# A change to a kernel

A Trainium2 kernel in raw Bass. Each change is traced through the code before it is run; then its result is given, and at the end why.

## The inputs

From the reference program:

~~~python
D_MODEL = 1024
BATCH = 1
SEQ = 256
DEPTH = 2
DEC_BATCH = 8
DEC_SEQ = 16
PAST_LEN = 256
CHUNK = 64
MIX_WIDTH = D_MODEL
CONV_CH = 512
CONV_K = 31
POOL_CH = MIX_WIDTH - CONV_CH
POOL_WINDOWS = (2, 4, 8, 16)
POOL_GROUPS = 4
POOL_GC = POOL_CH // POOL_GROUPS
POOL_HIST = 15
D_FF = 2816
N_EXPERTS = 8
TOP_K = 2
EXPERT_FF = 2816
N_DENSE = (DEPTH + 1) // 2
N_MOE = DEPTH // 2
EPS = 1e-6
kernel_name = 'hybrid_conv_pool_stream_step'
_drawn_inputs = setup_inputs
def setup_inputs(seed: int = 0) -> dict:
    key = jax.random.key(seed)
    ks = jax.random.split(key, 24)
    f32 = jnp.float32
    def nrm(k, shape, s):
        return s * jax.random.normal(k, shape, f32)
    return {
        'x_prompt': nrm(ks[0], (BATCH, SEQ, D_MODEL), 1.0),
        'x_sample': nrm(ks[1], (DEC_BATCH, DEC_SEQ, D_MODEL), 1.0),
        'state_conv': nrm(ks[2], (DEPTH, DEC_BATCH, CONV_K - 1, CONV_CH), 0.5),
        'state_pool': nrm(ks[3], (DEPTH, DEC_BATCH, POOL_HIST, POOL_CH), 1.0),
        'norm_mix': 1.0 + nrm(ks[4], (DEPTH, D_MODEL), 0.05),
        'w_in': nrm(ks[5], (DEPTH, D_MODEL, 2 * CONV_CH + POOL_CH), D_MODEL ** -0.5),
        'conv_w': nrm(ks[6], (DEPTH, CONV_K, CONV_CH), CONV_K ** -0.5),
        'conv_b': nrm(ks[7], (DEPTH, CONV_CH), 0.02),
        'conv_ln_g': 1.0 + nrm(ks[8], (DEPTH, CONV_CH), 0.05),
        'conv_ln_b': nrm(ks[9], (DEPTH, CONV_CH), 0.02),
        'pool_w': nrm(ks[10], (DEPTH, POOL_GROUPS, POOL_GC, POOL_GC), POOL_GC ** -0.5),
        'pool_scale': 1.0 + nrm(ks[11], (DEPTH, POOL_CH), 0.1),
        'w_out': nrm(ks[12], (DEPTH, MIX_WIDTH, D_MODEL), MIX_WIDTH ** -0.5),
        'norm_ffn': 1.0 + nrm(ks[13], (DEPTH, D_MODEL), 0.05),
        'dense_w_gate': nrm(ks[14], (N_DENSE, D_MODEL, D_FF), D_MODEL ** -0.5),
        'dense_w_up': nrm(ks[15], (N_DENSE, D_MODEL, D_FF), D_MODEL ** -0.5),
        'dense_w_down': nrm(ks[16], (N_DENSE, D_FF, D_MODEL), D_FF ** -0.5),
        'router_w': nrm(ks[17], (N_MOE, D_MODEL, N_EXPERTS), D_MODEL ** -0.5),
        'router_b': nrm(ks[18], (N_MOE, N_EXPERTS), 0.01),
        'moe_w_gate': nrm(ks[19], (N_MOE, N_EXPERTS, D_MODEL, EXPERT_FF), D_MODEL ** -0.5),
        'moe_w_up': nrm(ks[20], (N_MOE, N_EXPERTS, D_MODEL, EXPERT_FF), D_MODEL ** -0.5),
        'moe_w_down': nrm(ks[21], (N_MOE, N_EXPERTS, EXPERT_FF, D_MODEL), EXPERT_FF ** -0.5),
        'norm_final': 1.0 + nrm(ks[22], (D_MODEL,), 0.05),
    }
def setup_inputs(seed=0):
    import zlib
    import numpy as np
    out = dict(_drawn_inputs(seed))
    spreads = {}
    factors = {}
    for name, (base, spread) in spreads.items():
        noise = np.random.default_rng([zlib.crc32(name.encode()), seed]).standard_normal(out[name].shape)
        drawn = base * np.exp(spread * noise) if base else spread * noise
        out[name] = __import__('jax').numpy.asarray(drawn.astype(out[name].dtype))
    for name, factor in factors.items():
        out[name] = (out[name] * factor).astype(out[name].dtype)
    return out
~~~

## The kernel

This version passes the check below. Parts that the changes do not touch are left out, as marked.

~~~python
from contextlib import ExitStack
import numpy as np
import concourse.bass as bass
from concourse import mybir
F32 = mybir.dt.float32
F32R = mybir.dt.float32r
I32 = mybir.dt.int32
ALU = mybir.AluOpType
ACT = mybir.ActivationFunctionType
AXX = mybir.AxisListType.X
P = 128
D = 1024
KD = D // P
SEQ = 256
NSEQ, DSEQ = 8, 16
TOK = SEQ + NSEQ * DSEQ
NTB = TOK // P
CH = 512
NCB = CH // P
TAPS = 31
# ... lines 21 to 24 left out
NF = FF // FT
NE = 8
EPS = 1e-6
LAYERS = 2
TILE = 2048
CSEG = CHIST + DSEQ
CEXT = CHIST + SEQ + NSEQ * CSEG
# ... lines 32 to 45 stand in the diff
PST_BUF = [0, 1, 1]
Z_BANK = [0, 1, 6, 7]
# ... lines 48 to 52 left out
GEN_WIN = [[0] * 6, [8, 8, 7, 6, 7, 7]]
GEN_WOUT = [[1] * 4, [9, 9, 8, 8]]
GEN_DENSE = [2, 2, 1, 1, 2, 2]
GEN_MOE = [10, 10, 8, 7, 9, 9]
DENSE_UNITS = NF * NTB
PAIRS = NE // 2
SCATTER = {3: (0, 1), 4: (2, 3), 9: (4, 5)}
def build(nc, a):
    ctx = ExitStack()
    with ctx:
        base = 16512
        at = {}
        def place(name, floats, dt=F32, offset=None, parts=P):
            o = at["next"] if offset is None else offset
            t = nc.alloc_sbuf_tensor_at(name, [parts, floats], dt, offset=base + o)
            if offset is None:
                at["next"] = (o + floats * 4 + 31) // 32 * 32
            at[name] = o
            return t
# ... lines 72 to 76 left out
        w_lo = place("w_lo", 6 * TILE, F32R)
        x = place("x", NTB * D)
        a_hi = place("a_hi", KD * TOK, F32R)
        a_lo = place("a_lo", KD * TOK, F32R)
        e_floats = NCB * (CEXT + PEXT)
        ext = place("ext", e_floats)
        ident = place("ident", P)
        mean_w = place("mean_w", P)
        prm = place("prm", NPRM)
# ... lines 86 to 88 left out
        stat = place("stat", 12)
        mhalf = place("mhalf", 1)
# ... lines 91 to 103 stand in the diff
        ft_lo = place("ft_lo", 2 * FT, F32R, offset=s0 + 2048)
        silu = place("silu", FT, offset=s0 + 4096)
        act_b = place("act_b", FT, offset=s0 + 5120)
# ... lines 107 to 120 left out
        rsum = place("rsum", 2 * NTB, offset=s0 + 3104)
# ... lines 122 to 124 left out
        mask = place("mask", (NTB + 1) * NE, offset=ol + 9728)
        gate = place("gate", NTB * NE, offset=ol + 9856)
# ... lines 127 to 130 left out
        iota = ext[:, NTB * D + NTB * P + D:NTB * D + NTB * P + D + P]
        gbc = ext[:, NTB * D + NTB * P:NTB * D + NTB * P + D]
        def gate_e(tb):
            return gate[:, tb * NE:(tb + 1) * NE]
        ps = ctx.enter_context(nc.psum_tensor("ps", [P, 8, 512], F32))
# ... lines 136 to 161 left out
        S = {n: sem(n) for n in (
            "x_loaded0 x_loaded1 x_loaded2 const_loaded prm_loaded_sp prm_loaded_act prm_loaded_pool prm_turned prm_ready ssq_done ms_ready rstd_ready h_ready ht_done "
            "hT_hi hT_lo hist_loaded hist_turned hist_ready ext_zeroed blk_done sig_done gated "
# ... lines 165 to 171 stand in the diff
        loaded = [sem(f"loaded{i}") for i in range(6)]
        hi_ready = [sem(f"hi_ready{i}") for i in range(6)]
        lo_ready = [sem(f"lo_ready{i}") for i in range(6)]
        def slot(t, i):
            return t[:, i * TILE:(i + 1) * TILE]
        def load(sp, s, uses, src, rows):
            if not isinstance(uses, int) or uses > 0:
                sp.wait_ge(lo_ready[s], uses)
            sp.dma_start(slot(raw, s).rearrange("p (k n) -> p k n", k=rows), src).then_inc(loaded[s], 16)
        def make_hi(act, s, uses):
            act.wait_ge(loaded[s], uses * 16 + 16)
            act.activation(slot(w_hi, s), slot(raw, s), ACT.Copy).then_inc(hi_ready[s], 1)
        def make_lo(dve, s, uses):
# ... lines 185 to 190 stand in the diff
            return pe.matmul(out, ll, rh, start=False, stop=stop)
        class Ffn:
            def __init__(self, nb, gens, units, off, K):
                self.nb, self.gens, self.units, self.off, self.K = nb, gens, units, off, K
                self.step = 0
            def at(self, k):
                return Ffn(self.nb, self.gens, self.units, self.off, self.K + k)
            def slot(self, kind, c):
                return 3 * ((self.off + c) % 2) + "gud".index(kind)
            def uses(self, kind, c):
                return self.gens[self.slot(kind, c)] + (self.off + c) // 2 + self.K
            def count(self, l):
                return self.units + self.nb * self.off + l + 2 * self.nb * self.K
            def bank(self, l):
                return 6 + (self.nb * self.off + l) % 2
            def buf(self, l):
                return (self.nb * self.off + l) % 2
            def tiles(self, l):
                c, tb = divmod(l, self.nb)
                if self.nb == 1:
                    return [("g", c + 1), ("u", c + 1), ("d", c - 1)]
                return [[("d", c)], [("g", c + 1)], [("u", c + 1)]][tb]
            def units_of(self, first, n):
                return range(self.nb * first, self.nb * (first + n))
        moe_w = {"g": a["moe_w_gate"], "u": a["moe_w_up"], "d": a["moe_w_down"]}
        dense_w = {"g": a["dense_w_gate"], "u": a["dense_w_up"], "d": a["dense_w_down"]}
        def ffn_src(w, kind, e, c):
# ... lines 218 to 222 left out
                m = m[bass.ds(e, 1)].rearrange("o a b -> (o a) b")
            if kind == "d":
# ... lines 225 to 233 stand in the diff
            for kind in "gu":
                sp_tile(sp, f, dense_w, 0, kind, 0, 0)
            def tiles(g, l, shift, k):
# ... lines 237 to 246 left out
        def units_loop(eng, f, fn):
            head = 3 if f.nb > 1 else 5
            rounds = (NF - head - 2) // 2
            for l in f.units_of(0, head):
                fn(f, l, 0)
            with eng.Fori(0, rounds) as k:
                for l in f.units_of(head, 2):
                    g = f.at(k)
                    g.step = 2 * k
                    fn(g, l, 0)
            for l in f.units_of(head, 2):
                fn(f.at(rounds), l, 2 * rounds)
# ... lines 259 to 276 left out
        def mixture(eng, start, unit, finish):
            def pair(p, first, more):
                spec = lambda j: (2 * p + j, 2 * p + j, 0)
# ... lines 280 to 288 left out
            def body(done, e):
                spec = lambda j: (2 * done + j, e, 1 + j)
# ... lines 291 to 294 left out
        dense = Ffn(NTB, GEN_DENSE, 0, 0, 0)
# ... lines 296 to 308 left out
        def _(sp):
            def store(l, i):
# ... lines 311 to 316 left out
                src, done = (stage_p[b], f"stp_stored{b}") if pooled else (stage_c[:, b * CH:(b + 1) * CH], f"stc_stored{b}")
# ... lines 318 to 340 left out
            def unit(f, l, shift, item):
                for kind, c in f.tiles(l):
                    if wanted(f, kind, c, shift, item):
                        t = c + shift
                        e = item.prev[1] if t < 0 else item.nxt[1] if t >= NF else item.e
                        sp_tile(sp, f, moe_w, e, kind, c, f.step + t % NF if t != t % NF else f.step + t)
# ... lines 347 to 366 stand in the diff
                act.wait_ge(S["down_done" if kind == "d" else "gu_done"], done)
            make_hi(act, f.slot(kind, c), f.uses(kind, c))
# ... lines 369 to 413 left out
        def _(act):
            chain = [0]
            def link(ins):
                chain[0] += 1
                ins.then_inc(S["act_chain"], 1)
                act.wait_ge(S["act_chain"], chain[0])
            act.dma_start(ident[:, :], a["c_ident"]).then_inc(S["const_loaded"], 16)
            act.dma_start(cinv[:, :], a["c_inv"]).then_inc(S["const_loaded"], 16)
            for r, rows in PRM_ROWS[:PRM_ACT]:
                act.dma_start(prm_rows[r:r + rows.shape[0], 0:P], rows).then_inc(S["prm_loaded_act"], 16)
            for l in range(LAYERS):
                if l:
# ... lines 426 to 443 stand in the diff
                    act.wait_ge(S["hist_turned"], NCB * l + c + 1)
                    act.activation(c_sample(c, 0, CHIST), ps[:, 2 + c, 0:240].rearrange("p (s t) -> p s t", t=CHIST),
                                   ACT.Copy).then_inc(S["hist_ready"], 1)
                    act.activation(p_sample(c, 0, PHIST), ps[:, 2 + c, 240:360].rearrange("p (s t) -> p s t", t=PHIST),
                                   ACT.Copy).then_inc(S["hist_ready"], 1)
# ... lines 449 to 464 left out
                def diagonals(i, first, end):
                    c = PE_CONV[i]
                    for j in range(first, end):
                        col = C_CW + (l * TAPS + j) * NCB + c
                        act.activation(diag[i][:, j * P:(j + 1) * P], ident[:, :], ACT.Copy,
                                       scale=prm[:, col:col + 1]).then_inc(S["diag_ready"], 1)
# ... lines 471 to 506 left out
                for g in range(NCB):
                    act.wait_ge(S["z_done"], 4 * l + g + 1)
                    act.activation(a_hi[:, (4 + g) * TOK:(5 + g) * TOK], ps[:, Z_BANK[g], 0:TOK], ACT.Copy,
                                   scale=prm[:, C_PS + 4 * l + g:C_PS + 4 * l + g + 1]).then_inc(S["z_hi"], 1)
# ... lines 511 to 529 left out
                for c in range(NCB):
                    act.wait_ge(S["xn_done"], 4 * l + c + 1)
                    act.activation(y_sb(c), y_sb(c), ACT.Silu, scale=prm[:, C_LG + 4 * l + c:C_LG + 4 * l + c + 1],
                                   bias=prm[:, C_LB + 4 * l + c:C_LB + 4 * l + c + 1]).then_inc(S["c_done"], 1)
                for c in range(NCB):
                    act.wait_ge(S["c_done"], 4 * l + c + 1)
                    act.activation(a_hi[:, c * TOK:(c + 1) * TOK], y_sb(c), ACT.Copy).then_inc(S["c_hi"], 1)
                if l == 0:
                    act.wait_ge(S["wout_used"], 2)
# ... lines 539 to 545 stand in the diff
                    act_ft(act, dense, DENSE_UNITS - 1)
            act.wait_ge(S["wout_used"], 5)
            for kind in "gu":
                act_ffn_tile(act, Ffn(1, GEN_MOE, DENSE_UNITS, 0, 0), kind, 0)
            act.wait_ge(S["x_added"], 14)
            act.dma_start(rw_raw[:, :].rearrange("p (k e) -> p k e", k=KD),
                          a["router_w"][0].rearrange("(k p) e -> p k e", p=P)).then_inc(S["rw_loaded"], 16)
            act.dma_start(tri[:, :], a["c_tri"]).then_inc(S["tri_loaded"], 16)
# ... lines 554 to 565 stand in the diff
                               bias=rmax[:, NTB + tb:NTB + tb + 1]).then_inc(S["exp_done"], 1)
            def start(p, spec):
                f = Ffn(1, GEN_MOE, DENSE_UNITS, 0, NF * p)
# ... lines 569 to 575 left out
                act_ft(act, f, NF - 1)
                act_ye(act, f.count(NF), item.n)
# ... lines 578 to 587 stand in the diff
                act.wait_ge(S["h_ready"], 4 * NTB + tb + 1)
                act.dma_start(dst[tb], h[:, tb * D:(tb + 1) * D]).then_inc(S["y_stored"], 16)
            act.wait_ge(S["y_stored"], 16 * NTB)
            for b in range(2):
                act.wait_ge(S[f"stp_stored{b}"], 16 * LAYERS * pst_stores(b))
                act.wait_ge(S[f"stc_stored{b}"], 16 * LAYERS * sum(state_stores(i) for i in range(NPST + b, NST, 2)))
        @block.vector
        def _(dve):
            chain = [0]
            def link(ins):
# ... lines 598 to 630 stand in the diff
                if c == 0:
                    dve.wait_ge(S["ext_zeroed"], 2 * l + 2)
                dve.tensor_tensor(cext(c)[:, CHIST:CHIST + SEQ], ps[:, bank, 0:SEQ], sgm[:, 0:SEQ], ALU.mult)
                dve.tensor_tensor(c_sample(c, CHIST, DSEQ), streams(ps[:, bank, SEQ:TOK]), streams(sgm[:, SEQ:TOK]),
                                  ALU.mult).then_inc(S["gated"], 1)
            steps = [0]
            def conv(l, jobs, first, end):
# ... lines 638 to 640 left out
                for j in range(first, end):
                    for c, sample in jobs:
                        if not sample:
                            o, src = ps[:, 2 + c, 0:SEQ], cext(c)[:, j:j + SEQ]
                        else:
                            o = streams(ps[:, c, TOK:TOK + P] if c in PE_CONV else ps[:, 2 + c, SEQ:TOK])
                            src = c_sample(c, j, DSEQ)
# ... lines 648 to 659 left out
            def tile_lo(f, kind, c):
                make_lo(dve, f.slot(kind, c), f.uses(kind, c))
# ... lines 662 to 696 left out
            def one_hot(n, e, blk):
                for tb in range(NTB):
                    ins = dve.tensor_scalar(onehot[:, tb * P:(tb + 1) * P], iota,
                                            posb[:, bass.ds(e + (blk * NTB * NE + tb * NE), 1)], None, ALU.is_equal)
                ins.then_inc(S["onehot_ready"], 1)
# ... lines 702 to 712 left out
            def add_expert(spec, pieces):
                n, e, _ = spec
                for i in pieces:
# ... lines 716 to 718 left out
                    dve.scalar_tensor_tensor(out=o, in0=ps[:, 4 + i % 2, :],
                                             scalar=gate[:, bass.ds(e + tb * NE, 1)], in1=o,
                                             op0=ALU.mult, op1=ALU.add).then_inc(S["x_added"], 1)
            def add_y(tb):
                for dh in range(2):
                    o = x[:, tb * D + dh * 512:tb * D + dh * 512 + 512]
                    dve.tensor_tensor(o, o, ps[:, 2 * tb + dh, :], ALU.add).then_inc(S["x_added"], 1)
            dve.memset(mean_w[:, :], 1.0 / CH).then_inc(S["mean_w_ready"], 1)
            dve.memset(eps[:, :], EPS).then_inc(S["mean_w_ready"], 1)
# ... lines 728 to 739 stand in the diff
                gated(l, 1)
# ... lines 741 to 763 left out
                for c in range(NCB):
                    dve.tensor_tensor(y_sb(c), y_sb(c), sgm[:, :], ALU.mult).then_inc(S["xn_done"], 1)
                for c in range(NCB):
# ... lines 767 to 794 stand in the diff
            dve.wait_ge(S["lg_turned"], 1)
            dve.wait_ge(S["rb_loaded"], 16)
            dve.wait_ge(S["low_loaded"], 16)
# ... lines 798 to 801 left out
            dve.tensor_scalar(rmax[:, NTB:2 * NTB], rmax[:, 0:NTB], -1.0, None, ALU.mult).then_inc(S["lg_ready"], 1)
# ... lines 803 to 813 left out
            link(ins)
            link(dve.tensor_tensor(cmp_gt[:, :], cmp_gt[:, :], cmp_eq[:, :], ALU.add))
# ... lines 816 to 829 stand in the diff
            link(dve.tensor_tensor(post[:, :], post[:, :], mask[:, 0:NTB * NE], ALU.mult))
            for b in range(3):
                ins = dve.tensor_scalar(posb[:, b * NTB * NE:(b + 1) * NTB * NE], post[:, :], 1.0, float(P * b),
                                        ALU.subtract, ALU.subtract)
            link(ins)
# ... lines 835 to 848 stand in the diff
            def finish(f, item):
# ... lines 850 to 854 left out
                if not isinstance(item.n, int):
                    dve.reg_add(last, last, 12)
# ... lines 857 to 886 stand in the diff
                    for kind in "gu":
                        pe.wait_ge(lo_ready[f.slot(kind, c)], f.uses(kind, c) + 1)
# ... lines 889 to 904 left out
            def unit_down(f, l, shift):
# ... lines 906 to 911 left out
                step = (c + shift) % NF
# ... lines 913 to 920 left out
            def pe_unit(f, l, shift, item):
                static = isinstance(f.step, int)
                true = l + shift if item is not None and static else None
                prev = item is not None and item.prev is not None
                if true == 0:
                    pe.wait_ge(S["xT_lo"], 2 * item.n + 2)
                unit_gu(f, l)
                if true == 0:
                    turn_one_hot(item)
                if prev and true in SCATTER:
                    scatter(item.prev[0], 1 - item.parity, SCATTER[true])
                if l > 0 or prev:
                    unit_turn(f, l - 1)
                if l > 1 or prev:
                    if true == 2 and prev:
                        pe.wait_ge(S["ye_lo_ready"], 2 * item.prev[0] + 2)
                    unit_down(f, l - 2, shift)
                if true == 9 and item.nxt is not None:
                    gather(item.nxt[0])
# ... lines 940 to 953 left out
            def scatter(n, parity, pieces):
                for i in pieces:
                    tb, dh = divmod(i, 2)
                    if i >= 2:
                        pe.wait_ge(S["x_added"], 6 * n + 18 + i - 1)
                    pe.matmul(ps[:, 4 + i % 2, :], pt[parity][:, tb * P:(tb + 1) * P],
                              ye_hi[:, dh * 512:dh * 512 + 512], start=True, stop=False)
# ... lines 961 to 968 stand in the diff
                                           ident[:, :])
                    ins.then_inc(S["st_turned"], 1)
                for j in range(12):
                    s, m = divmod(j, 2)
                    if m == 0:
                        pe.wait_ge(lo_ready[s], GEN_WIN[l][s] + 1)
# ... lines 975 to 1054 left out
                pe.wait_ge(S["c_lo"], 4 * (l + 1))
# ... lines 1056 to 1058 left out
                    w_out(2, tb)
                    w_out(3, tb).then_inc(S["y_blk"], 1)
# ... lines 1061 to 1076 stand in the diff
                              blk(a_hi, k), blk(a_lo, k), k == 0, k == KD - 1)
            ins.then_inc(S["logits_done"], 1)
            pe.wait_ge(S["lgt_ready"], 1)
            for tb in range(NTB):
                ins = pe.transpose(ps[:, 4, tb * NE:(tb + 1) * NE], lgt[0:NE, tb * P:(tb + 1) * P], ident[0:NE, 0:NE])
            ins.then_inc(S["lg_turned"], 1)
# ... lines 1083 to 1100 left out
        def _(pool):
            chain = [0]
            def link(ins):
                chain[0] += 1
                ins.then_inc(S["pool_chain"], 1)
                pool.wait_ge(S["pool_chain"], chain[0])
# ... lines 1107 to 1118 stand in the diff
                    .then_inc(S["ext_zeroed"], 1)
                pool.wait_ge(S["ext_zeroed"], 2 * l + 2)
                pool.wait_ge(S["p_done"], 8 * (l + 1))
                pool.wait_ge(S["hist_ready"], 2 * NCB * (l + 1))
# ... lines 1123 to 1125 left out
                for g in range(NCB):
                    w = 2 << g
                    for prompt in (True, False):
# ... lines 1129 to 1138 left out
                        src, k = e, 1
                        for step in range(g + 1):
# ... lines 1141 to 1143 left out
                            src, k = dst, 2 * k
# ... lines 1145 to 1150 left out
                        if prompt:
                            link(ins)
# ... lines 1153 to 1165 stand in the diff
_OUTS = [("y_prompt", (1, SEQ, D)), ("y_sample", (NSEQ, DSEQ, D)), ("new_conv_prompt", (LAYERS, 1, CHIST, CH)),
         ("new_pool_prompt", (LAYERS, 1, PHIST, CH)), ("new_conv_sample", (LAYERS, NSEQ, CHIST, CH)),
# ... lines 1168 to 1194 left out
~~~

## The check

Each version is built for the chip and then run in the instruction-level simulator with its race detector on. The run must end, and the outputs must be finite and agree with the reference within bounds. A version can fail by a data race, a semaphore race, a deadlock, NaN or inf, wrong values, a read of memory that it has not written, or a refusal by the build. The simulator fills memory that was never written with NaN and refuses most reads of bytes that still belong to an earlier tile.

## Change 1, to the kernel above

~~~diff
--- before.py
+++ after.py
@@ -32,14 +32,13 @@
 PSEG = PHIST + DSEQ
 PEXT = PHIST + SEQ + NSEQ * PSEG
 WIN = TOK
-C_MIX, C_FFN, C_CB, C_LG, C_LB, C_PS, C_CW = 0, 16, 32, 40, 48, 56, 64
+C_CB, C_LG, C_LB, C_PS, C_CW = 0, 8, 16, 24, 32
 NPRM = C_CW + LAYERS * TAPS * NCB
 WIN_TILES = [0, 2, 4, 5, 1, 3]
 WIN_BANK = [0, 1, 6, 7] * 3
 A_BLK, B_BLK, P_BLK = [0, 1, 8, 9], [2, 3, 10, 11], [4, 5, 6, 7]
 WOUT_TILES = [2, 3, 0, 1]
 WOUT_SLOT = [0, 1, 4, 5]
-HT_BANK = [6, 7, 0, 1]
 STATES = [(True, 0, 4), (True, 4, 4), (True, 0, 0), (False, 0, 3), (False, 3, 3), (False, 6, 2), (False, 0, 0)]
 NST, NPST = len(STATES), 3
 ST_BANK = [4, 5, 4, 0, 1, 6, 7]
@@ -91,13 +90,13 @@
         eps = place("eps", 1)
         s0 = (at["next"] + 31) // 32 * 32
         hist = place("hist", 3 * CH, offset=s0)
-        prm_rows = place("prm_rows", 3 * P, offset=s0)
         pool_w = place("pool_w", NCB * P, offset=s0)
         sgm = place("sgm", WIN, offset=s0 + 2048)
         win_a = place("win_a", 271, offset=s0 + 3584)
         win_b = place("win_b", 271, offset=s0 + 4704)
         stage_p = [place("stage_p0", CH, offset=s0 + 3584), place("stage_p1", CH, offset=s0)]
         stage_c = place("stage_c", 2 * CH, offset=s0 + 2048)
+        prm_rows = place("prm_rows", 3 * P, offset=at["w_lo"] + 5 * TILE * 4)
         diag = [place("diag2", 32 * P, offset=at["w_hi"] + 2 * TILE * 4),
                 place("diag3", 32 * P, offset=at["w_lo"] + 2 * TILE * 4)]
         ft_hi = place("ft_hi", 2 * FT, F32R, offset=s0)
@@ -165,7 +164,7 @@
             "p_done poolw_loaded conv_step conv_done pe_conv_done y_ready mean_done xc_done sq_done var_done "
             "sd_ready xn_done diag_ready c_done c_hi c_lo z_in z_done z_hi z_lo st_turned st_copied stp_stored0 stp_stored1 stc_stored0 stc_stored1 y_blk mhalf_ready "
             "wout_used x_added gu_done silu_done act_done turned ft_hi_ready ft_lo_ready down_done "
-            "gbc_loaded final_gain tri_loaded iota_loaded y_stored rw_loaded rw_hi_ready rw_lo_ready mean_w_ready rb_loaded low_loaded logits_done lgt_ready lg_turned lg_ready "
+            "gbc_loaded tri_loaded iota_loaded y_stored rw_loaded rw_hi_ready rw_lo_ready mean_w_ready rb_loaded low_loaded logits_done lgt_ready lg_turned lg_ready "
             "exp_done mask_ready pos_done cnt_ready onehot_ready gathered pt_turned pt_ready xT_hi xT_lo "
             "ye_hi_ready ye_lo_ready scattered x_complete dve_chain act_chain pool_chain"
         ).split()}
@@ -185,6 +184,14 @@
             dve.wait_ge(hi_ready[s], uses + 1)
             dve.tensor_tensor(slot(w_lo, s), slot(raw, s), slot(w_hi, s).bitcast(F32), ALU.subtract)\
                .then_inc(lo_ready[s], 1)
+        def ht_bank(tb, half):
+            return (4 if tb == NTB - 1 else 6) + half
+        def ht_view(t, tb, half):
+            return t[:, half * 4 * TOK:(half + 1) * 4 * TOK].rearrange("p (k t) -> p k t", t=TOK)[:, :, tb * P:(tb + 1) * P]
+        def ht_psum(tb, half):
+            return ps[:, ht_bank(tb, half), :].rearrange("p (k t) -> p k t", t=P)
+        def ht_count(n, tb, half):
+            return 2 * (NTB * n + tb) + half + 1
         def product(pe, out, lh, ll, rh, rl, start, stop):
             pe.matmul(out, lh, rh, start=start, stop=False)
             pe.matmul(out, lh, rl, start=False, stop=False)
@@ -225,9 +232,10 @@
                 return m[bass.ds(c * FT, FT), :].rearrange("(k p) n -> p k n", p=P)
             return m.rearrange("(k p) n -> p k n", p=P)[:, :, bass.ds(c * FT, FT)]
         PRM_ROWS = [(c, a[name].rearrange("l (k p) -> (l k) p", p=P)) for c, name in (
-            (C_MIX, "norm_mix"), (C_FFN, "norm_ffn"), (C_CB, "conv_b"), (C_LG, "conv_ln_g"), (C_LB, "conv_ln_b"),
-            (C_PS, "pool_scale"))]
-        PRM_ACT = 2
+            (C_CB, "conv_b"), (C_LG, "conv_ln_g"), (C_LB, "conv_ln_b"), (C_PS, "pool_scale"))]
+        PRM_ACT = 1
+        GAINS = [a["norm_mix"][0:1, :], a["norm_ffn"][0:1, :], a["norm_mix"][1:2, :], a["norm_ffn"][1:2, :],
+                 a["norm_final"].rearrange("(o d) -> o d", o=1)]
         def sp_tile(sp, f, w, e, kind, c, c_expr):
             load(sp, f.slot(kind, c), f.uses(kind, c), ffn_src(w, kind, e, c_expr), 2 if kind == "d" else KD)
         def sp_dense(sp, f):
@@ -347,20 +355,22 @@
             def finish(f, item):
                 sp_tile(sp, f, moe_w, item.e, "d", NF - 1, NF - 1)
             mixture(sp, start, unit, finish)
+        def act_square(act, n, tb):
+            if n == 0:
+                act.wait_ge(S[f"x_loaded{tb}"], 16)
+            elif n < 4:
+                act.wait_ge(S["x_added"], 6 * (n - 1) + 2 * tb + 2)
+            act.activation(ext[:, tb * D:(tb + 1) * D], x[:, tb * D:(tb + 1) * D], ACT.Square,
+                           accum_out=stat[:, tb:tb + 1]).then_inc(S["ssq_done"], 1)
+        def act_hT(act, n, tb):
+            for half in range(2):
+                act.wait_ge(S["ht_done"], ht_count(n, tb, half))
+                act.activation(ht_view(a_hi, tb, half), ht_psum(tb, half), ACT.Copy).then_inc(S["hT_hi"], 1)
         def act_norm(act, n):
-            for tb in range(NTB):
-                if n == 0:
-                    act.wait_ge(S[f"x_loaded{tb}"], 16)
-                elif n < 4:
-                    act.wait_ge(S["x_added"], 6 * (n - 1) + 2 * tb + 2)
-                act.activation(ext[:, tb * D:(tb + 1) * D], x[:, tb * D:(tb + 1) * D], ACT.Square,
-                               accum_out=stat[:, tb:tb + 1]).then_inc(S["ssq_done"], 1)
-        def act_hT(act, n, gcol):
-            for k in range(KD):
-                act.wait_ge(S["ht_done"], KD * n + k + 1)
-                scale = 1.0 if gcol is None else prm[:, gcol + k:gcol + k + 1]
-                act.activation(a_hi[:, k * TOK:(k + 1) * TOK], ps[:, HT_BANK[k % 4], 0:TOK], ACT.Copy, scale=scale)\
-                   .then_inc(S["hT_hi"], 1)
+            act_square(act, n, 0)
+            act_square(act, n, 1)
+            act_hT(act, n, 0)
+            act_square(act, n, 2)
         def act_ffn_tile(act, f, kind, c):
             done = f.count(f.nb * (c - 1))
             if not isinstance(done, int) or done > 0:
@@ -426,18 +436,14 @@
                     act.wait_ge(S["gu_done"], DENSE_UNITS)
                     make_hi(act, 0, GEN_WIN[l][0])
                 act_norm(act, 2 * l)
+                act_hT(act, 2 * l, 1)
+                act_hT(act, 2 * l, 2)
                 if l == 0:
                     act.wait_ge(S["prm_turned"], 1)
                     act.activation(prm[:, :], ps[:, 2, 0:NPRM], ACT.Copy).then_inc(S["prm_ready"], 1)
                     act.wait_ge(S["prm_ready"], 1)
-                act.dma_start(hist[0:120, 0:2 * CH].rearrange("p (g c) -> p g c", g=2),
-                              a["state_conv"][l].rearrange("(g s) t c -> (s t) g c", g=2))\
-                   .then_inc(S["hist_loaded"], 16)
-                act.dma_start(hist[0:120, 2 * CH:3 * CH], a["state_pool"][l].rearrange("s t c -> (s t) c"))\
-                   .then_inc(S["hist_loaded"], 16)
                 if l == 0:
                     make_hi(act, 0, GEN_WIN[l][0])
-                act_hT(act, 2 * l, C_MIX + KD * l)
                 for s in range(1, 4):
                     make_hi(act, s, GEN_WIN[l][s])
                 for c in range(NCB):
@@ -539,7 +545,8 @@
                     for kind in "gu":
                         act_ffn_tile(act, dense, kind, 0)
                     act_norm(act, 1)
-                    act_hT(act, 1, C_FFN)
+                    act_hT(act, 1, 1)
+                    act_hT(act, 1, 2)
                     act.wait_ge(S["wout_used"], 3)
                     units_loop(act, dense, lambda f, l, shift: act_unit(act, f, l, shift, None))
                     act_silu(act, dense, DENSE_UNITS - 1)
@@ -554,12 +561,13 @@
             act.dma_start(low[:, :], a["c_low"]).then_inc(S["low_loaded"], 16)
             act.dma_start(rb[:, :], a["router_b"].to_broadcast([P, NE])).then_inc(S["rb_loaded"], 16)
             act_norm(act, 3)
+            act_hT(act, 3, 1)
+            act_hT(act, 3, 2)
             act.wait_ge(S["wout_used"], 6)
             for kind in "gu":
                 act_ffn_tile(act, Ffn(1, GEN_MOE, DENSE_UNITS, 0, 0), kind, 1)
             act.wait_ge(S["rw_loaded"], 16)
             act.activation(rw_hi[:, :], rw_raw[:, :], ACT.Copy).then_inc(S["rw_hi_ready"], 1)
-            act_hT(act, 3, None)
             act.wait_ge(S["lg_ready"], 1)
             for tb in range(NTB):
                 act.activation(gate_e(tb), lg[:, tb * NE:(tb + 1) * NE], ACT.Exp,
@@ -578,10 +586,7 @@
             mixture(act, start, lambda f, l, shift, item: act_unit(act, f, l, shift, item), finish)
             act.wait_ge(S["x_complete"], 1)
             for tb in range(NTB):
-                act.activation(ext[:, tb * D:(tb + 1) * D], x[:, tb * D:(tb + 1) * D], ACT.Square,
-                               accum_out=stat[:, tb:tb + 1]).then_inc(S["ssq_done"], 1)
-            act.dma_start(gbc, a["norm_final"].rearrange("(o d) -> o d", o=1).to_broadcast([P, D]))\
-               .then_inc(S["final_gain"], 16)
+                act_square(act, 4, tb)
             yp = a["y_prompt"][0].rearrange("(t p) d -> t p d", p=P)
             dst = [yp[0], yp[1], a["y_sample"].rearrange("s t d -> (s t) d")]
             for tb in range(NTB):
@@ -598,33 +603,33 @@
                 chain[0] += 1
                 ins.then_inc(S["dve_chain"], 1)
                 dve.wait_ge(S["dve_chain"], chain[0])
-            def dve_norm(n, gain=None, tile=None):
-                dve.wait_ge(S["ssq_done"], NTB * (n + 1))
-                ms, r = stat[:, 3:6], stat[:, 6:9]
-                dve.tensor_scalar(ms, stat[:, 0:3], 1.0 / D, EPS, ALU.mult, ALU.add).then_inc(S["ms_ready"], 1)
-                if tile is not None:
-                    make_lo(dve, *tile)
-                dve.wait_ge(S["rstd_ready"], n + 1)
-                if gain is not None:
-                    dve.wait_ge(S[gain], 16)
+            def mean_square(n, tb):
+                dve.wait_ge(S["ssq_done"], NTB * n + tb + 1)
+                dve.tensor_scalar(stat[:, 3 + tb:4 + tb], stat[:, tb:tb + 1], 1.0 / D, EPS, ALU.mult, ALU.add)\
+                   .then_inc(S["ms_ready"], 1)
+            def norm_row(n, tb):
+                dve.wait_ge(S["rstd_ready"], NTB * n + tb + 1)
+                dve.wait_ge(S["gbc_loaded"], 16 * (n + 1))
+                dve.scalar_tensor_tensor(out=h[:, tb * D:(tb + 1) * D], in0=x[:, tb * D:(tb + 1) * D],
+                                         scalar=stat[:, 6 + tb:7 + tb], in1=gbc, op0=ALU.mult, op1=ALU.mult)\
+                   .then_inc(S["h_ready"], 1)
+            def dve_hT(n, tb):
+                for half in range(2):
+                    dve.wait_ge(S["hT_hi"], ht_count(n, tb, half))
+                    dve.tensor_tensor(ht_view(a_lo, tb, half), ht_psum(tb, half), ht_view(a_hi, tb, half).bitcast(F32),
+                                      ALU.subtract).then_inc(S["hT_lo"], 1)
+            def dve_norm(n, add, tiles):
                 for tb in range(NTB):
-                    o, i = h[:, tb * D:(tb + 1) * D], x[:, tb * D:(tb + 1) * D]
-                    if gain is None:
-                        dve.tensor_scalar(o, i, r[:, tb:tb + 1], None, ALU.mult).then_inc(S["h_ready"], 1)
-                    else:
-                        dve.scalar_tensor_tensor(out=o, in0=i, scalar=r[:, tb:tb + 1], in1=gbc, op0=ALU.mult,
-                                                 op1=ALU.mult).then_inc(S["h_ready"], 1)
-            def dve_hT(n, gcol):
-                for k in range(KD):
-                    dve.wait_ge(S["hT_hi"], KD * n + k + 1)
-                    o, hi, src = (a_lo[:, k * TOK:(k + 1) * TOK], a_hi[:, k * TOK:(k + 1) * TOK].bitcast(F32),
-                                  ps[:, HT_BANK[k % 4], 0:TOK])
-                    if gcol is None:
-                        ins = dve.tensor_tensor(o, src, hi, ALU.subtract)
-                    else:
-                        ins = dve.scalar_tensor_tensor(out=o, in0=src, scalar=prm[:, gcol + k:gcol + k + 1], in1=hi,
-                                                       op0=ALU.mult, op1=ALU.subtract)
-                    ins.then_inc(S["hT_lo"], 1)
+                    add(tb)
+                    if tb == NTB - 1:
+                        dve_hT(n, 0)
+                    mean_square(n, tb)
+                    if tb < len(tiles):
+                        make_lo(dve, *tiles[tb])
+                    if tb == NTB - 1:
+                        dve_hT(n, 1)
+                    norm_row(n, tb)
+                dve_hT(n, 2)
             def gated(l, c):
                 bank = WIN_BANK[A_BLK[c]]
                 dve.wait_ge(S["sig_done"], 4 * l + c + 1)
@@ -728,12 +733,14 @@
             dve.memset(mhalf[:, :], -0.5).then_inc(S["mhalf_ready"], 1)
             for l in range(LAYERS):
                 if l == 0:
-                    dve_norm(0)
+                    dve_norm(0, lambda tb: None, [])
                     make_lo(dve, 0, GEN_WIN[l][0])
+                    dve.wait_ge(S["prm_ready"], 1)
                 else:
-                    dve_norm(2, tile=(0, GEN_WIN[l][0]))
-                dve.wait_ge(S["prm_ready"], 1)
-                dve_hT(2 * l, C_MIX + KD * l)
+                    def add(tb):
+                        dve.wait_ge(S["down_done"], DENSE_UNITS - NTB + tb + 1)
+                        add_y(tb)
+                    dve_norm(2, add, [(0, GEN_WIN[l][0])])
                 for s in range(1, 6):
                     make_lo(dve, s, GEN_WIN[l][s])
                 gated(l, 0)
@@ -767,28 +774,19 @@
                     dve.wait_ge(S["c_hi"], 4 * l + c + 1)
                     dve.tensor_tensor(a_lo[:, c * TOK:(c + 1) * TOK], y_sb(c),
                                       a_hi[:, c * TOK:(c + 1) * TOK].bitcast(F32), ALU.subtract).then_inc(S["c_lo"], 1)
-                if l == 0:
-                    for kind in "gu":
-                        tile_lo(dense, kind, 0)
-                for tb in range(NTB):
+                def add(tb):
                     dve.wait_ge(S["y_blk"], NTB * l + tb + 1)
                     add_y(tb)
+                f = dense if l == 0 else Ffn(1, GEN_MOE, DENSE_UNITS, 0, 0)
+                dve_norm(2 * l + 1, add, [(f.slot(kind, 0), f.uses(kind, 0)) for kind in "gu"])
                 if l == 0:
-                    dve_norm(1)
-                    dve_hT(1, C_FFN)
                     units_loop(dve, dense, lambda f, l, shift: dve_unit(f, l, shift, None))
                     act_mul(dense, DENSE_UNITS - 1)
                     ft_low(dense, DENSE_UNITS - 1)
-                    for tb in range(NTB):
-                        dve.wait_ge(S["down_done"], DENSE_UNITS - NTB + tb + 1)
-                        add_y(tb)
             first = Ffn(1, GEN_MOE, DENSE_UNITS, 0, 0)
-            dve_norm(3, "gbc_loaded", tile=(first.slot("g", 0), first.uses("g", 0)))
-            dve_hT(3, None)
             dve.wait_ge(S["rw_hi_ready"], 1)
             dve.tensor_tensor(rw_lo[:, :], rw_raw[:, :], rw_hi[:, :].bitcast(F32), ALU.subtract)\
                .then_inc(S["rw_lo_ready"], 1)
-            tile_lo(first, "u", 0)
             dve.wait_ge(S["logits_done"], 1)
             dve.tensor_copy(lgt[0:NE, :], ps[0:NE, 2, 0:TOK]).then_inc(S["lgt_ready"], 1)
             dve.memset(mask[:, NTB * NE:(NTB + 1) * NE], 0.0)
@@ -816,14 +814,6 @@
             link(dve.tensor_reduce(rank[:, :], cmp_gt[:, :].rearrange("p (t j) -> p t j", j=NE), AXX, ALU.add))
             dve.tensor_scalar(mask[:, 0:NTB * NE], rank[:, :], 2.0, None, ALU.is_lt).then_inc(S["mask_ready"], 1)
             dve.wait_ge(S["mask_ready"], 1)
-            dve.wait_ge(S["exp_done"], NTB)
-            link(dve.tensor_tensor(gate[:, :], gate[:, :], mask[:, 0:NTB * NE], ALU.mult))
-            link(dve.tensor_reduce(rsum[:, 0:NTB], gate[:, :].rearrange("p (t e) -> p t e", e=NE), AXX, ALU.add))
-            link(dve.reciprocal(rsum[:, NTB:2 * NTB], rsum[:, 0:NTB]))
-            for tb in range(NTB):
-                ins = dve.tensor_scalar(gate[:, tb * NE:(tb + 1) * NE], gate[:, tb * NE:(tb + 1) * NE],
-                                        rsum[:, NTB + tb:NTB + tb + 1], None, ALU.mult)
-            link(ins)
             dve.wait_ge(S["iota_loaded"], 16)
             dve.wait_ge(S["pos_done"], 1)
             link(dve.tensor_scalar(post[:, :], ps[:, 3, 0:NTB * NE], float(CH), 1.0, ALU.mult, ALU.add))
@@ -835,14 +825,23 @@
             link(dve.tensor_scalar(cnt_f[:, 0:NE], ps[:, 3, NTB * NE:(NTB + 1) * NE], float(CH), None, ALU.mult))
             link(dve.tensor_reduce(cnt_f[:, NE:NE + 1], cnt_f[:, 0:NE], AXX, ALU.max))
             dve.tensor_copy(cnt_i[:, :], cnt_f[:, :]).then_inc(S["cnt_ready"], 1)
+            one_hot(0, 0, 0)
+            dve.wait_ge(S["exp_done"], NTB)
+            link(dve.tensor_tensor(gate[:, :], gate[:, :], mask[:, 0:NTB * NE], ALU.mult))
+            link(dve.tensor_reduce(rsum[:, 0:NTB], gate[:, :].rearrange("p (t e) -> p t e", e=NE), AXX, ALU.add))
+            link(dve.reciprocal(rsum[:, NTB:2 * NTB], rsum[:, 0:NTB]))
+            for tb in range(NTB):
+                ins = dve.tensor_scalar(gate[:, tb * NE:(tb + 1) * NE], gate[:, tb * NE:(tb + 1) * NE],
+                                        rsum[:, NTB + tb:NTB + tb + 1], None, ALU.mult)
+            link(ins)
             for kind in "gu":
                 tile_lo(first, kind, 1)
             last = dve.alloc_register("residual_adds")
             dve.reg_mov(last, 18 + 6 * NE)
             def start(p, spec):
                 f = Ffn(1, GEN_MOE, DENSE_UNITS, 0, NF * p)
-                one_hot(*spec)
                 if not (isinstance(p, int) and p == 0):
+                    one_hot(*spec)
                     for kind in "gu":
                         tile_lo(f, kind, 0)
                 dve_xT(spec[0])
@@ -857,30 +856,24 @@
             mixture(dve, start, dve_unit, finish)
             dve.wait_ge(S["x_added"], dve.snap(last, min_val=66, max_val=66 + 12 * NE))
             dve.memset(stat[:, 0:3], 0.0).then_inc(S["x_complete"], 1)
-            dve_norm(4, "final_gain")
+            for tb in range(NTB):
+                mean_square(4, tb)
+                norm_row(4, tb)
         @block.tensor
         def _(pe):
-            def pe_hT(n):
-                pe.wait_ge(S["h_ready"], NTB * (n + 1))
-                for k in range(KD):
-                    if k >= 4:
-                        pe.wait_ge(S["hT_lo"], KD * n + k - 3)
-                    for tb in range(NTB):
-                        ins = pe.transpose(ps[:, HT_BANK[k % 4], tb * P:(tb + 1) * P],
-                                           h[:, tb * D + k * P:tb * D + (k + 1) * P], ident[:, :])
-                    ins.then_inc(S["ht_done"], 1)
+            def pe_hT(n, blocks):
+                for tb in blocks:
+                    pe.wait_ge(S["h_ready"], NTB * n + tb + 1)
+                    for half in range(2):
+                        if tb == 1:
+                            pe.wait_ge(S["hT_lo"], ht_count(n, 0, half))
+                        for k in range(4 * half, 4 * half + 4):
+                            ins = pe.transpose(ps[:, ht_bank(tb, half), (k % 4) * P:(k % 4 + 1) * P],
+                                               h[:, tb * D + k * P:tb * D + (k + 1) * P], ident[:, :])
+                        ins.then_inc(S["ht_done"], 1)
             def blk(ap, i, width=TOK):
                 return ap[:, i * width:(i + 1) * width]
             pe.wait_ge(S["const_loaded"], 32)
-            pe.wait_ge(S["prm_loaded_sp"], 16 * LAYERS)
-            pe.wait_ge(S["prm_loaded_act"], 16 * PRM_ACT)
-            pe.wait_ge(S["prm_loaded_pool"], 16 * (6 - PRM_ACT))
-            pe.transpose(ps[:, 2, 0:64], prm_rows[0:64, 0:P], ident[0:64, 0:64])
-            for l in range(LAYERS):
-                n = TAPS * NCB
-                ins = pe.transpose(ps[:, 2, 64 + l * n:64 + (l + 1) * n], prm_rows[0:n, (1 + l) * P:(2 + l) * P],
-                                   ident[0:n, 0:n])
-            ins.then_inc(S["prm_turned"], 1)
             def unit_gu(f, l):
                 c, tb = divmod(l, f.nb)
                 if tb == 0:
@@ -961,8 +954,18 @@
                     pe.matmul(ps[:, 4 + i % 2, :], pt[parity][:, tb * P:(tb + 1) * P],
                               ye_lo[:, dh * 512:dh * 512 + 512], start=False, stop=True).then_inc(S["scattered"], 1)
             for l in range(LAYERS):
-                pe_hT(2 * l)
-                pe.wait_ge(S["hT_lo"], KD * (2 * l + 1))
+                pe_hT(2 * l, range(NTB))
+                if l == 0:
+                    pe.wait_ge(S["prm_loaded_sp"], 16 * LAYERS)
+                    pe.wait_ge(S["prm_loaded_act"], 16 * PRM_ACT)
+                    pe.wait_ge(S["prm_loaded_pool"], 16 * (len(PRM_ROWS) - PRM_ACT))
+                    pe.transpose(ps[:, 2, 0:C_CW], prm_rows[0:C_CW, 0:P], ident[0:C_CW, 0:C_CW])
+                    for l in range(LAYERS):
+                        n = TAPS * NCB
+                        ins = pe.transpose(ps[:, 2, C_CW + l * n:C_CW + (l + 1) * n], prm_rows[0:n, (1 + l) * P:(2 + l) * P],
+                                           ident[0:n, 0:n])
+                    ins.then_inc(S["prm_turned"], 1)
+                pe.wait_ge(S["hT_lo"], ht_count(2 * l, 2, 1))
                 def states(i):
                     for c in range(NCB):
                         ins = pe.transpose(ps[0:state_rows(i), ST_BANK[i], c * P:(c + 1) * P], state_cols(i, c),
@@ -1061,16 +1064,23 @@
                 pe.wait_ge(S["y_blk"], NTB * (l + 1))
                 pe.sem_inc(S["wout_used"], 1)
                 if l == 0:
-                    pe_hT(1)
-                    pe.wait_ge(S["x_added"], 6)
-                    pe.wait_ge(S["hT_lo"], 2 * KD)
-                    units_loop(pe, dense, lambda f, l, shift: pe_unit(f, l, shift, None))
+                    pe_hT(1, range(2))
+                    def dense_unit(f, l, shift):
+                        if l < NTB and shift == 0 and isinstance(f.step, int):
+                            if l == 2:
+                                pe_hT(1, [2])
+                                pe.wait_ge(S["x_added"], 6)
+                            pe.wait_ge(S["hT_lo"], ht_count(1, l, 1))
+                            if l == 0:
+                                pe.wait_ge(S["hT_lo"], ht_count(1, 1, 0))
+                        pe_unit(f, l, shift, None)
+                    units_loop(pe, dense, dense_unit)
                     unit_turn(dense, DENSE_UNITS - 1)
                     unit_down(dense, DENSE_UNITS - 2, 0)
                     unit_down(dense, DENSE_UNITS - 1, 0)
-            pe_hT(3)
+            pe_hT(3, range(NTB))
             pe.wait_ge(S["x_added"], 18)
-            pe.wait_ge(S["hT_lo"], 4 * KD)
+            pe.wait_ge(S["hT_lo"], ht_count(3, 2, 1))
             pe.wait_ge(S["rw_lo_ready"], 1)
             for k in range(KD):
                 ins = product(pe, ps[0:NE, 2, 0:TOK], rw_hi[:, k * NE:(k + 1) * NE], rw_lo[:, k * NE:(k + 1) * NE],
@@ -1107,12 +1117,27 @@
             def rsqrt(out, src, width, ready, n, done):
                 pool.wait_ge(S[ready], n)
                 pool.tensor_tensor(out, src, mhalf[:, 0:1].to_broadcast([P, width]), ALU.pow).then_inc(S[done], 1)
+            pool.dma_start(gbc, GAINS[0].to_broadcast([P, D])).then_inc(S["gbc_loaded"], 16)
             for r, rows in PRM_ROWS[PRM_ACT:]:
                 pool.dma_start(prm_rows[r:r + rows.shape[0], 0:P], rows).then_inc(S["prm_loaded_pool"], 16)
+            def scales(n):
+                for tb in range(NTB):
+                    rsqrt(stat[:, 6 + tb:7 + tb], stat[:, 3 + tb:4 + tb], 1, "ms_ready", NTB * n + tb + 1, "rstd_ready")
+            def load_gain(n):
+                pool.dma_start(gbc, GAINS[n].to_broadcast([P, D])).then_inc(S["gbc_loaded"], 16)
+            def load_history(l):
+                pool.dma_start(hist[0:120, 0:2 * CH].rearrange("p (g c) -> p g c", g=2),
+                               a["state_conv"][l].rearrange("(g s) t c -> (s t) g c", g=2))\
+                    .then_inc(S["hist_loaded"], 16)
+                pool.dma_start(hist[0:120, 2 * CH:3 * CH], a["state_pool"][l].rearrange("s t c -> (s t) c"))\
+                    .then_inc(S["hist_loaded"], 16)
             pool.wait_ge(S["mhalf_ready"], 1)
             for l in range(LAYERS):
-                rsqrt(stat[:, 6:9], stat[:, 3:6], 3, "ms_ready", 2 * l + 1, "rstd_ready")
-                pool.wait_ge(S["ht_done"], KD * (2 * l + 1))
+                scales(2 * l)
+                if l:
+                    pool.wait_ge(S["down_done"], DENSE_UNITS)
+                load_history(l)
+                pool.wait_ge(S["ht_done"], ht_count(2 * l, 2, 1))
                 pool.memset(ext[:, 0:NCB * CEXT].rearrange("p (c t) -> p c t", t=CEXT)[:, :, 0:CHIST], 0.0)\
                     .then_inc(S["ext_zeroed"], 1)
                 pool.memset(ext[:, NCB * CEXT:].rearrange("p (c t) -> p c t", t=PEXT)[:, :, 0:PHIST], 0.0)\
@@ -1153,13 +1178,14 @@
                         else:
                             ins.then_inc(S["z_in"], 1)
                             pool.wait_ge(S["z_in"], 4 * l + g + 1)
-                if l == 0:
-                    rsqrt(stat[:, 6:9], stat[:, 3:6], 3, "ms_ready", 2, "rstd_ready")
-            pool.wait_ge(S["c_lo"], 4 * LAYERS)
-            pool.dma_start(gbc, a["norm_ffn"][1:2, :].to_broadcast([P, D])).then_inc(S["gbc_loaded"], 16)
-            pool.dma_start(iota, a["c_iota"]).then_inc(S["iota_loaded"], 16)
-            for n in (4, 5):
-                rsqrt(stat[:, 6:9], stat[:, 3:6], 3, "ms_ready", n, "rstd_ready")
+                pool.wait_ge(S["var_done"], l + 1)
+                load_gain(2 * l + 1)
+                if l == LAYERS - 1:
+                    pool.dma_start(iota, a["c_iota"]).then_inc(S["iota_loaded"], 16)
+                scales(2 * l + 1)
+                pool.wait_ge(S["h_ready"], NTB * (2 * l + 2))
+                load_gain(2 * l + 2)
+            scales(4)
 _INS = ["x_prompt", "x_sample", "state_conv", "state_pool", "norm_mix", "w_in", "conv_w", "conv_b", "conv_ln_g",
         "conv_ln_b", "pool_w", "pool_scale", "w_out", "norm_ffn", "dense_w_gate", "dense_w_up", "dense_w_down",
         "router_w", "router_b", "moe_w_gate", "moe_w_up", "moe_w_down", "norm_final"]
~~~

### Trace

1. Hunks in order.
- Constants: `C_MIX`, `C_FFN` and `HT_BANK` go; `C_CW` becomes 32.
- Placement: `prm_rows` moves from `s0` to slot 5 of `w_lo`.
- Semaphores: `final_gain` goes.
- New helpers `ht_bank`, `ht_view`, `ht_psum`, `ht_count`: h^T is now made per token block and half, in banks 6, 7 (blocks 0, 1) and 4, 5 (block 2).
- `PRM_ROWS` shrinks to four entries, `PRM_ACT` to 1; `GAINS` is added.
- ACT: `act_square`, `act_hT` and `act_norm` are interleaved by block; the history DMAs leave ACT; the final norm uses `act_square`.
- DVE: `mean_square`, `norm_row`, `dve_hT`, `dve_norm` work by block, with `gbc` as gain everywhere; the residual adds move into `dve_norm`; the first `one_hot` moves ahead of the gate arithmetic.
- PE: `pe_hT(n, blocks)`; the parameter transposes move inside the layer loop; the dense start is wrapped by `dense_unit`.
- Pool: gain loads, history loads and one-column `scales`.

2. Parameter rows. The entries are 8 rows each at 0, 8, 16, 24, so 32 rows fill `prm_rows[0:C_CW, 0:P]`. The taps take 124 rows per layer at column blocks 1 and 2. ACT loads one entry (16), Pool loads three (48), and PE waits `16 * (len(PRM_ROWS) - PRM_ACT)` = 48. NPRM is 32 + 248 = 280 columns of bank 2. Counts agree. `prm_rows` takes 1536 bytes at `w_lo` + 40960, inside the 8192 bytes of slot 5. Is slot 5 overwritten early? DVE writes it in `make_lo(dve, 5, ...)`, after `dve.wait_ge(S["prm_ready"], 1)`, which follows the PE transposes. Closed for that writer.

3. The value of `ht_count`: `2 * (NTB * n + tb) + half + 1`. For n = 0 the six values are 1 to 6; for n = 1, 7 to 12; for n = 2, 13 to 18; for n = 3, 19 to 24. ACT increments `hT_hi`, DVE `hT_lo` and PE `ht_done` twice per block, so six per norm. The shapes also agree: `ht_view` takes four k planes of 128 tokens, and `ht_psum` is four times 128 floats of one bank.

4. First norm, by hand. ACT squares blocks 0 and 1 after `x_loaded0` and `x_loaded1`. DVE waits `ssq_done` 1 and writes stat column 3. Pool waits `ms_ready` 1, writes column 6 and raises `rstd_ready` to 1. DVE waits for that and for `gbc_loaded` 16, met by Pool's first DMA, and gives `h_ready` 1. Block 1 follows the same way.
PE transposes block 0 into banks 6 and 7, raising `ht_done` to 1 and 2. ACT copies both, then squares block 2. DVE at tb = 2 runs `dve_hT(0, 0)` and raises `hT_lo` to 2. PE waits 1 and then 2 before it writes block 1 into the same banks, so reuse is ordered behind both readers: ACT's increment precedes DVE's wait, and DVE's precedes PE's.

5. Does that order close a cycle? `mean_square(0, 2)` needs `ssq_done` 3. ACT reaches `act_square(act, n, 2)` after `act_hT(act, n, 0)`, which needs only `ht_done` 2. DVE's `dve_hT(0, 1)` needs `hT_hi` 4, from ACT's `act_hT(act, 2 * l, 1)`, which needs `ht_done` 4; PE gets there with `hT_lo` 2. Then `norm_row(0, 2)` gives `h_ready` 3, PE fills banks 4 and 5, and ACT and DVE finish with counts of 6. No cycle here.

6. PE after `pe_hT(2 * l, range(NTB))` in the first trip, where `l` is 0:
`if l == 0:` is true. Its three parameter waits are met by the loads of step 2. Then the moved block runs `for l in range(LAYERS):` to place the two tap tables at columns 32 to 155 and 156 to 279. Both trips are correct for their own purpose, and `ins.then_inc(S["prm_turned"], 1)` fires. ACT copies bank 2 to `prm`, raises `prm_ready`, and DVE passes its wait.

7. Which `l` holds afterwards? The inner loop is a plain Python loop in the same function `_(pe)` as the outer `for l in range(LAYERS):`, and no inner function stands around it. Both bind the same local. After the inner loop `l` is 1, and nothing resets it before the outer loop's next trip. In the old text this inner loop stood before the outer one, where the rebinding did no harm.

8. The next line is `pe.wait_ge(S["hT_lo"], ht_count(2 * l, 2, 1))`. With `l` = 1 this is `ht_count(2, 2, 1)` = 2 * (3 * 2 + 2) + 1 + 1 = 18. The intended value was `ht_count(0, 2, 1)` = 6. At this place `hT_lo` can be at most 6.

9. Can the other engines bring `hT_lo` to 18 without PE? Increments 7 to 12 come from `dve_norm(1, ...)`. Before that DVE must pass `gated(l, 0)`, which waits `dve.wait_ge(S["sig_done"], 4 * l + c + 1)` = 1 and reads a w_in product from PSUM. It must also pass `dve.wait_ge(S["y_blk"], NTB * l + tb + 1)` in `add`, and `y_blk` is raised only by PE's `w_out(3, tb).then_inc(S["y_blk"], 1)`, which stands after the hanging wait on PE. Even if `sig_done` were raised somehow, `y_blk` stays 0. So `hT_lo` stops at 6 and PE waits for ever. ACT's `act_norm(act, 1)` likewise waits `x_added` 2, raised by the same add.

10. Does the build refuse first? The waits are legal integers and the transposes have legal operands: 32 rows against a 32 by 32 identity, output at 32 columns. The one-column `pow` on Pool reads SBUF `stat` and `mhalf` only. The new DVE subtraction has one PSUM input, `ht_psum`, and one SBUF input. Nothing printed is refused.

11. Does a race come before the hang? The Pool history DMA writes `hist` at `s0`, which `prm_rows` no longer shares. Pool's memsets of `ext` wait `ht_done` 6; every h row is then transposed, so the `gbc` reads are over, and the squares preceded them. Bank 2 is not used by the norm. SP's raw loads and the place of `h` are in lines left out, so an overlap of `h` cannot be judged; these orders seem otherwise sound.

12. Remaining places, briefly. For `dense_unit`, l = 0 waits `ht_count(1, 0, 1)` = 8 and `ht_count(1, 1, 0)` = 9, since bank 6 is reused by unit 0; l = 1 waits 10, before bank 7; l = 2 waits 12. Layer 2's adds wait `down_done`, and the `gbc` loads wait `h_ready` of the norm before. These are never reached. With `l` = 1 the unseen PE lines of the first layer would also use second-layer counts, and `if l == 0:` after w_out would skip the dense units.

13. Weighing. The rebound `l` is decided by Python scoping alone and holds on every schedule; it stops PE at its first wait after the parameter transposes, with 6 of 18. A race in unseen aliasing is only possible. The forecast is a deadlock: PE on `hT_lo`, ACT and DVE on what PE would have produced.

Verdict before the run: it deadlocks (chance of passing: 2 in 100).

### Result

The version deadlocked.

~~~text
DeadlockException: Deadlock detected!
simulate(): machine quiescent with 19 timeline(s) still parked — deadlock:
  core 0 I-120: parked on SemWait { wait: SyncWait { sync_type: semaphore, id: 207, ant_name: Some("lo_ready4"), wait_mode: sem_ge_imm, wait_value: Some(1), wait_reg: None }, receive_overhead_ns: 0 }
  core 0 I-12353: parked on SemWait { wait: SyncWait { sync_type: semaphore, id: 123, ant_name: Some("p_done"), wait_mode: sem_ge_imm, wait_value: Some(8), wait_reg: None }, receive_overhead_ns: 8 }
  core 0 I-1447: parked on SemWait { wait: SyncWait { sync_type: semaphore, id: 117, ant_name: Some("hist_turned"), wait_mode: sem_ge_imm, wait_value: Some(1), wait_reg: None }, receive_overhead_ns: 8 }
  core 0 I-4035: parked on SemWait { wait: SyncWait { sync_type: semaphore, id: 201, ant_name: Some("hi_ready4"), wait_mode: sem_ge_imm, wait_value: Some(1), wait_reg: None }, receive_overhead_ns: 7 }
[cut]
~~~

## Trying a fix

Steps 7 to 9 found it: PE waits for 18. Starved behind it are ACT on `hist_turned` 1, Pool on `p_done` 8 and DVE on `hi_ready4` 1; PE's line is cut. The tap loop needs its own name. Likely next: unit 1 turns before block 2 is transposed.

~~~diff
--- before.py
+++ after.py
@@ -961,7 +961,7 @@
                     pe.wait_ge(S["prm_loaded_pool"], 16 * (len(PRM_ROWS) - PRM_ACT))
                     pe.transpose(ps[:, 2, 0:C_CW], prm_rows[0:C_CW, 0:P], ident[0:C_CW, 0:C_CW])
-                    for l in range(LAYERS):
+                    for layer in range(LAYERS):
                         n = TAPS * NCB
-                        ins = pe.transpose(ps[:, 2, C_CW + l * n:C_CW + (l + 1) * n], prm_rows[0:n, (1 + l) * P:(2 + l) * P],
+                        ins = pe.transpose(ps[:, 2, C_CW + layer * n:C_CW + (layer + 1) * n], prm_rows[0:n, (1 + layer) * P:(2 + layer) * P],
                                            ident[0:n, 0:n])
                     ins.then_inc(S["prm_turned"], 1)
@@ -1068,6 +1068,7 @@
                     def dense_unit(f, l, shift):
                         if l < NTB and shift == 0 and isinstance(f.step, int):
+                            if l == 1:
+                                pe_hT(1, [2])
                             if l == 2:
-                                pe_hT(1, [2])
                                 pe.wait_ge(S["x_added"], 6)
                             pe.wait_ge(S["hT_lo"], ht_count(1, l, 1))
~~~

PE keeps `l` = 0 and waits for 6. `unit_turn(f, 0)` in unit 1 likely needs ACT and DVE work that follows `act_hT(act, 1, 2)` and `dve_hT(1, 2)`; transposing block 2 before unit 1 breaks that cycle, and `h_ready` 6 already orders banks 4 and 5 behind `add_y(2)`. Left-out aliases of `gbc` and bank 2's reuse after the `prm` copy remain risks. Chance of passing: 77 in 100.

The patched version passed the check.

The run confirms that the two hunks together pass, the patched version not having been run on a chip. Renaming the index cures the fault. The first hunk was never run alone, so the need of the second is not proven: what `unit_turn` waits for is a guess at left-out lines. With it PE waits for `h_ready` 6 before unit 1's products instead of before unit 2's; the blockwise norm stays.

## Why change 1 failed

The rule is Python scoping in the code: a nested loop that reuses the index rebinds it. Before the change the tap loop stood ahead of the layer loop. A chip would hang too, since the semaphore cannot reach 18.

For the likely second cycle, a step that other engines need before they can serve a unit must be issued before PE waits on that unit. `pe_hT(1)` used to complete before the dense units.

The trace in hindsight. Steps 7 and 8 decided it, and the cause is the real one. Step 12 is false in "the `gbc` loads wait `h_ready` of the norm before": `load_gain(2 * l + 1)` waits `var_done` of `l + 1`; only `load_gain(2 * l + 2)` waits `h_ready`. The same step listed the `dense_unit` waits (8 and 9, 10, 12, all correct) without following DVE and ACT into the third block, and so missed the likely second deadlock. Step 9's chain holds, though DVE parks earlier, at `hi_ready4`. The doubt in step 11 about where `h` lies rested on left-out lines; the pass of the patched version shows no race there in the simulator.

To carry over. When a block is moved into a Python loop, check whether its own loop rebinds the outer index, and recompute the next wait with the leftover value. When a producer step is deferred into a later unit, check that no earlier unit waits on an engine parked on that step.
